# A change to a kernel

A Trainium2 kernel in Tile. Each change is traced through the code before it is run; then its result is given, and at the end why.

## The inputs

From the reference program:

~~~python
D_MODEL = 2048
BATCH = 1
SEQ = 256
DEPTH = 2
N_A = DEPTH // 2
N_B = DEPTH - N_A
POOL_WINDOWS = (2, 4, 8, 16)
N_POOL_GROUPS = len(POOL_WINDOWS)
POOL_GROUP = D_MODEL // N_POOL_GROUPS
N_DIFF_HEADS = D_MODEL // 256
DIFF_HEAD_DIM = D_MODEL // N_DIFF_HEADS // 2
V_HEAD_DIM = 2 * DIFF_HEAD_DIM
ROT_DIM = DIFF_HEAD_DIM // 4
ROPE_THETA = 500000.0
Q_BLOCK = 128
D_FF = -(-8 * D_MODEL // (3 * 256)) * 256
EPS = 1e-6
kernel_name = "yoco_pool_diffattn_hybrid"
_drawn_inputs = setup_inputs
def setup_inputs(seed: int = 0) -> dict:
    key = jax.random.key(seed)
    ks = jax.random.split(key, 20)
    f32 = jnp.float32
    D = D_MODEL
    def gain(k, shape):
        return 1.0 + 0.05 * jax.random.normal(k, shape, f32)
    return {
        "x": jax.random.normal(ks[0], (BATCH, SEQ, D), f32),
        "norm_mix_pre": gain(ks[1], (DEPTH, D)),
        "norm_mix_post": gain(ks[2], (DEPTH, D)),
        "norm_ffn_pre": gain(ks[3], (DEPTH, D)),
        "norm_ffn_post": gain(ks[4], (DEPTH, D)),
        "w_pool": jax.random.normal(ks[5], (N_A, N_POOL_GROUPS, POOL_GROUP, POOL_GROUP), f32) * POOL_GROUP ** -0.5,
        "pool_scale": 1.0 + 0.1 * jax.random.normal(ks[6], (N_A, D), f32),
        "kv_norm": gain(ks[7], (D,)),
        "w_kv": jax.random.normal(ks[8], (D, 2 * D), f32) * D ** -0.5,
        "w_q": jax.random.normal(ks[9], (N_B, D, D), f32) * D ** -0.5,
        "lambda_q1": 0.1 * jax.random.normal(ks[10], (N_B, DIFF_HEAD_DIM), f32),
        "lambda_k1": 0.1 * jax.random.normal(ks[11], (N_B, DIFF_HEAD_DIM), f32),
        "lambda_q2": 0.1 * jax.random.normal(ks[12], (N_B, DIFF_HEAD_DIM), f32),
        "lambda_k2": 0.1 * jax.random.normal(ks[13], (N_B, DIFF_HEAD_DIM), f32),
        "subln_gain": gain(ks[14], (N_B, V_HEAD_DIM)),
        "w_o": jax.random.normal(ks[15], (N_B, D, D), f32) * D ** -0.5,
        "w_ffn_gate": jax.random.normal(ks[16], (DEPTH, D, D_FF), f32) * D ** -0.5,
        "w_ffn_up": jax.random.normal(ks[17], (DEPTH, D, D_FF), f32) * D ** -0.5,
        "w_ffn_down": jax.random.normal(ks[18], (DEPTH, D_FF, D), f32) * D_FF ** -0.5,
    }
def setup_inputs(seed=0):
    import zlib
    import numpy as np
    out = dict(_drawn_inputs(seed))
    spreads = {}
    factors = {}
    for name, (base, spread) in spreads.items():
        noise = np.random.default_rng([zlib.crc32(name.encode()), seed]).standard_normal(out[name].shape)
        drawn = base * np.exp(spread * noise) if base else spread * noise
        out[name] = __import__('jax').numpy.asarray(drawn.astype(out[name].dtype))
    for name, factor in factors.items():
        out[name] = (out[name] * factor).astype(out[name].dtype)
    return out
~~~

## The kernel

This version passes the check below. Parts that the changes do not touch are left out, as marked.

~~~python
import math
from contextlib import ExitStack
import numpy as np
import concourse.bass as bass
import concourse.tile as tile
from concourse import mybir
from concourse.masks import make_identity
from concourse._compat import with_exitstack
F32 = mybir.dt.float32
F32R = mybir.dt.float32r
I32 = mybir.dt.int32
AF = mybir.ActivationFunctionType
ALU = mybir.AluOpType
AX = mybir.AxisListType
PSUM = bass.MemoryType.PSUM
P = 128
D = 2048
S = 256
NT = D // P
DFF = 5632
FT = DFF // P
NH = 8
HD = 128
VD = 256
ROT = 32
CB = 512
KC = 2
AHEAD = 3
RAWS = 11
LEAD = 8
QT = 4
SETS = 4
SLOTS = 68
def seven(i):
    return True
HASTE = 200
WINDOWS = (2, 4, 8, 16)
EPS = 1e-6
SPAN = 144
LAMBDA_INIT = 0.8 - 0.6 * math.exp(-0.3 * 1)
SCALE = HD ** -0.5
MASKED = -1e30
LAM = 5 * NT + 2
NCOL = LAM + 4
RSQRT_SEED = float(0x5F3759DF)
@with_exitstack
def yoco_kernel(ctx: ExitStack, tc: tile.TileContext, ins, out):
    nc = tc.nc
    const = ctx.enter_context(tc.tile_pool(name="const", bufs=1))
    hlp = ctx.enter_context(tc.tile_pool(name="hlp", bufs=SLOTS))
    wp = ctx.enter_context(tc.tile_pool(name="wp", bufs=3))
    tmp = ctx.enter_context(tc.tile_pool(name="tmp", bufs=2))
    tiny = ctx.enter_context(tc.tile_pool(name="tiny", bufs=2))
    dram = ctx.enter_context(tc.tile_pool(name="dram", bufs=1, space=bass.MemoryType.DRAM))
    psm = ctx.enter_context(tc.tile_pool(name="psm", bufs=6, space=PSUM))
    pss = ctx.enter_context(tc.tile_pool(name="pss", bufs=2, space=PSUM))
    count = [0]
    def uid(s):
        count[0] += 1
        return f"{s}_{count[0]}"
    def slot(dtype=F32):
        return hlp.tile([P, 512], dtype, tag="hl", name=uid("hl"))
    def bank():
        return psm.tile([P, 512], F32, tag="mm", name=uid("mm"))
    def side():
        return pss.tile([P, 512], F32, tag="ms", name=uid("ms"))
    def half(tag="h", bufs=4):
        return tmp.tile([P, 256], F32, tag=tag, name=uid(tag), bufs=bufs)
    def small(n, tag, dtype=F32, bufs=2):
        return tiny.tile([P, n], dtype, tag=tag, name=uid(tag), bufs=bufs)
    xrow = [[slot() for _ in range(4)] for _ in range(2)]
    x_in = ins["x"][0]
    for c in range(4):
        for tb in range(2):
            nc.sync.dma_start(xrow[tb][c], x_in[tb * P:(tb + 1) * P, c * CB:(c + 1) * CB])
    band = []
    for i in range(2):
        band.append(slot()[:, :2 * (SPAN + 16)].rearrange("p (g u) -> p g u", g=2))
        nc.sync.dma_start(band[i], ins["band"][:, 2 * i:2 * i + 2, :])
    cols = const.tile([P, NCOL], F32, name="cols")
    nc.gpsimd.dma_start(cols, ins["cols"])
    ident = const.tile([P, P], F32, name="ident")
    make_identity(nc, ident)
    ones = const.tile([P, P], F32, name="ones")
    nc.gpsimd.memset(ones, 1.0)
    eps = const.tile([P, 1], F32, name="eps")
    nc.vector.memset(eps, EPS)
    mask = const.tile([P, 2 * P], F32, name="mask")
# ... lines 89 to 95 left out
    def piece(w, r, c0):
        pieces.append(w[r:r + KC * P, c0:c0 + CB].rearrange("(kt p) n -> p kt n", p=P))
        return len(pieces) - 1
    def plan_block(w, rows, c0):
        for r in range(0, rows, KC * P):
            plan.append(("split", piece(w, r, c0)))
    def plan_plain(w0, c0, w1, c1):
        for r in range(0, D, KC * P):
            for w, c in ((w0, c0), (w1, c1)):
                plan.append(("split", piece(w, r, c)))
    def plan_seven(w, c0, c1):
# ... lines 107 to 109 left out
        def at(r0, c):
            return [piece(w, r0 + i * KC * P, c) for i in range(n)]
# ... lines 112 to 118 left out
        t1 = [("t1", key, i) for i in range(n)]
        early = [("sum", t1[i], b11[i], b12[i], True, False) for i in range(n)]
        early += [("sum", b12[i], b12[i], b22[i], False, False) for i in range(n)]
        place = len(plan)
        for i, e in enumerate(early):
            plan.insert(place - (len(early) - i) - 1, e) if place > 2 * len(early) else plan.append(e)
        t2 = [("sum", b11[i], t1[i], b22[i], False, False) for i in range(n)]
        t4 = [("sum", b21[i], b11[i], b21[i], False, True) for i in range(n)]
        body = []
        body += [("split", b11[i]) for i in range(n)]
# ... lines 129 to 142 left out
    LEFT = (FT - 4 * SETS) // KC
    ORDER = []
# ... lines 145 to 174 left out
    PAIRS = (DFF // CB - 1) // 2
    def plan_ffn(l):
        w_g, w_u = ins["w_ffn_gate"][l], ins["w_ffn_up"][l]
        plan_plain(w_g, 2 * PAIRS * CB, w_u, 2 * PAIRS * CB)
        for i in range(PAIRS):
            for n, w in enumerate((w_g, w_u)):
                if seven(2 * i + n):
                    plan_seven(w, 2 * i * CB, (2 * i + 1) * CB)
                else:
                    plan_plain(w, 2 * i * CB, w, (2 * i + 1) * CB)
        plan_down(ins["w_ffn_down"][l])
# ... lines 186 to 205 left out
    ready = []
# ... lines 207 to 209 left out
    def load_weights(upto):
        while loaded[0] < min(upto, len(by_turn)):
            i = by_turn[loaded[0]]
            raw = wp.tile([P, KC, CB], F32, tag="wr", name=uid("wr"), bufs=RAWS)
            nc.sync.dma_start(raw, pieces[i])
            raws[i] = raw
            loaded[0] += 1
    gate = [None, None]
    def behind(i, ins):
        if gate[i] is not None:
            tc.add_manual_dep(
                ins.ins, gate[i].ins.name,
                mybir.DependencyInfo(mybir.DependencyClass.NoSync, mybir.DependencyReason.DATA), reason="queue")
    def taken(i):
        uses[i] -= 1
        got = raws[i]
        if not uses[i]:
            del raws[i]
        return got
    def stage_weights(upto):
        while len(ready) < upto and staged[0] < len(plan):
            op = plan[staged[0]]
            staged[0] += 1
            for i in (op[1:2] if op[0] == "split" else op[2:4]):
                if isinstance(i, int):
                    load_weights(turns_of[i] + 1)
            if op[0] == "sum":
                _, to, a, b, new, by_dma = op
                if new:
                    raws[to] = wp.tile([P, KC, CB], F32, tag="wr", name=uid("wr"), bufs=RAWS)
                dst, x0, x1 = taken(to), taken(a), taken(b)
                if by_dma:
                    nc.gpsimd.dma_start(dst, x0 if b == to else x1, accum_op=ALU.add)
                else:
                    behind(1, nc.vector.tensor_tensor(out=dst, in0=x0, in1=x1, op=ALU.add))
            else:
                src = taken(op[1])
                wh = wp.tile([P, KC, CB], F32R, tag="wh", name=uid("wh"), bufs=AHEAD + 1)
                wl = wp.tile([P, KC, CB], F32R, tag="wl", name=uid("wl"), bufs=AHEAD + 1)
                behind(0, nc.scalar.copy(wh, src))
                behind(1, nc.vector.tensor_tensor(out=wl, in0=src, in1=wh.bitcast(F32), op=ALU.subtract))
                ready.append((wh, wl))
            load_weights(loaded_for(staged[0]))
    seen = [0]
    met = [0]
    def loaded_for(step):
        while met[0] < step:
            op = plan[met[0]]
            met[0] += 1
            for i in (op[1:2] if op[0] == "split" else op[2:4]):
                if isinstance(i, int):
                    seen[0] = max(seen[0], turns_of[i] + 1)
        return seen[0] + LEAD
    used = [0]
    def take_weights():
        i = used[0]
        used[0] += 1
        got = ready[i]
        ready[i] = None
        return got
    def next_weights():
        stage_weights(used[0] + 1 + AHEAD)
        return take_weights()
    later = []
    def nothing():
        pass
    def run_later(n=1):
        for _ in range(min(n, len(later))):
            later.pop(0)()
    def parts(xs, k, tb):
        if isinstance(xs[k], tuple):
            c = (k % 2) * S + tb * P
            return xs[k][0][:, c:c + P], xs[k][1][:, c:c + P]
        return xs[k][:, tb * P:(tb + 1) * P], xs[k][:, S + tb * P:S + (tb + 1) * P]
    def triple(ps, x, w, j, first, last):
        nc.tensor.matmul(ps, x[0], w[0][:, j, :], start=first, stop=False, skip_group_check=True)
        nc.tensor.matmul(ps, x[0], w[1][:, j, :], start=False, stop=False, skip_group_check=True)
        nc.tensor.matmul(ps, x[1], w[0][:, j, :], start=False, stop=last, skip_group_check=True)
    def group_plain(xs, feed=None, pace=lambda k0: 1, ahead=None):
        ps = [[bank() for _ in range(2)] for _ in range(2)]
        def product(tb, c, k0, w):
            for j in range(KC):
                k = k0 + j
                triple(ps[tb][c], parts(xs, k, tb), w, j, k == 0, k == NT - 1)
# ... lines 294 to 310 left out
        for k0 in range(k1, NT, KC):
            if feed is not None:
                feed(k0)
            for c in range(2):
                w = next_weights()
                for tb in range(2):
                    product(tb, c, k0, w)
                run_later(pace(k0))
        return [[lambda tb=tb, c=c: ps[tb][c] for c in range(2)] for tb in range(2)]
    def group_seven(xs, mix, pace=1):
        x, y = bank(), bank()
        z = v = None
        def product(ps, side_of, first, n=QT):
            for k0 in range(0, n, KC):
                w = next_weights()
                for j in range(KC):
                    triple(ps, side_of(k0 + j), w, j, first and k0 + j == 0, False)
                run_later(pace)
        def keep(ps):
            s = slot()
            with tc.high_priority(offset=HASTE):
                nc.scalar.copy(s, ps)
            return s
        def of(name):
            hi, lo = mix[name]
            return lambda k: (hi[:, k * P:(k + 1) * P], lo[:, k * P:(k + 1) * P])
        product(x, lambda k: parts(xs, k, 0), True)
        u1 = keep(x)
        product(y, lambda k: parts(xs, QT + k, 0), True)
        product(x, of("s2"), False)
        u2 = keep(x)
        z = bank()
        product(z, of("s1"), True)
        d = slot()
        with tc.high_priority(offset=HASTE):
            nc.vector.tensor_tensor(out=d, in0=z, in1=u2, op=ALU.subtract)
        product(x, of("s3"), False)
        u3 = keep(x)
        v = bank()
        product(v, of("s4"), True)
        product(x, lambda k: parts(xs, QT + k, 1), False)
        ps = [[y, v], [x, z]]
        for k0 in range(2 * QT, NT, KC):
            for c in range(2):
                w = next_weights()
                for tb in range(2):
                    for j in range(KC):
                        k = k0 + j
                        triple(ps[tb][c], parts(xs, k, tb), w, j, False, k == NT - 1)
                run_later(pace)
        def sum_of(ps, other, op):
            def get():
                s = slot()
                with tc.high_priority(offset=HASTE):
                    nc.vector.tensor_tensor(out=s, in0=ps, in1=other, op=op)
                return s
            return get
        return [
            [sum_of(y, u1, ALU.add), sum_of(v, d, ALU.add)],
            [lambda: x, sum_of(z, u3, ALU.subtract)],
        ]
    def block_r(xs, done, feed=None, tail=0, ps=None, k_from=0, pace=1):
        fresh = ps is None
        if fresh:
            ps = [bank() for _ in range(2)]
        end = len(xs) - 1
        def product(tb, k0, w):
            for j in range(KC):
                k = k0 + j
                triple(ps[tb], parts(xs, k, tb), w, j, fresh and k == 0, k == end)
        tail *= KC
        for k0 in range(k_from, len(xs) - tail, KC):
            if feed is not None:
                feed(k0)
            w = next_weights()
            for tb in range(2):
                product(tb, k0, w)
            run_later(pace)
        if tail:
            k1 = len(xs) - tail
            ws = []
            stage_weights(used[0] + AHEAD + 1)
            for k0 in range(k1, len(xs), KC):
                if feed is not None:
                    feed(k0)
                ws.append(take_weights())
                product(0, k0, ws[-1])
            done(0, ps[0])
            for i, w in enumerate(ws):
                product(1, k1 + i * KC, w)
                if i + 1 < len(ws):
                    stage_weights(used[0] + i + 1)
            done(1, ps[1])
        else:
            for tb in range(2):
                done(tb, ps[tb])
    def split(dst, src, gain):
        hi, lo = dst[:, :S], dst[:, S:]
        if gain is None:
            i0 = nc.scalar.copy(hi, src)
            i1 = nc.vector.tensor_tensor(out=lo, in0=src, in1=hi.bitcast(F32), op=ALU.subtract)
        else:
            i0 = nc.scalar.mul(hi, src, gain)
            i1 = nc.vector.scalar_tensor_tensor(
                out=lo, in0=src, scalar=gain, in1=hi.bitcast(F32), op0=ALU.mult, op1=ALU.subtract)
        return i0, i1
    def rsqrt(src, scale, base=None, first=False):
        n = src.shape[1]
        a = small(n, "rs_a")
        if base is None:
            nc.vector.tensor_scalar(out=a, in0=src, scalar1=scale, scalar2=EPS, op0=ALU.mult, op1=ALU.add)
        else:
            nc.vector.scalar_tensor_tensor(out=a, in0=src, scalar=scale, in1=base, op0=ALU.mult, op1=ALU.add)
        sd = small(n, "rs_sd")
        i0 = nc.scalar.activation(sd, src, AF.Sqrt, bias=eps if base is None else base, scale=scale)
        y = small(n, "rs_y")
        nc.vector.reciprocal(y, sd)
# ... lines 428 to 436 left out
    def gain_at(c0):
        return lambda k: cols[:, c0 + k:c0 + k + 1]
    mix_pre = [gain_at(0), gain_at(NT)]
    ffn_pre = [gain_at(2 * NT), gain_at(3 * NT)]
    kv_gain = gain_at(4 * NT)
    lam_p = small(2, "lam_p")
    for i in range(2):
        nc.vector.tensor_tensor(
            out=lam_p[:, i:i + 1], in0=cols[:, LAM + 2 * i:LAM + 2 * i + 1],
            in1=cols[:, LAM + 2 * i + 1:LAM + 2 * i + 2], op=ALU.mult)
    ps = side()
    nc.tensor.matmul(ps[:, 0:2], ones, lam_p, start=True, stop=True)
    lam_e = small(2, "lam_e")
    nc.scalar.activation(lam_e, ps[:, 0:2], AF.Exp)
    neg_lam = const.tile([P, 1], F32, name="neg_lam")
    nc.vector.tensor_tensor(out=neg_lam, in0=lam_e[:, 1:2], in1=lam_e[:, 0:1], op=ALU.subtract)
    nc.vector.tensor_scalar(out=neg_lam, in0=neg_lam, scalar1=-LAMBDA_INIT, scalar2=None, op0=ALU.add)
    nc.scalar.activation(small(2, "warm"), lam_e, AF.Sqrt)
    subln = const.tile([P, 2], F32, name="subln")
    nc.vector.tensor_scalar(out=subln, in0=cols[:, 5 * NT:5 * NT + 2], scalar1=1.0 - LAMBDA_INIT, scalar2=None, op0=ALU.mult)
    def on_rows(v):
        rows = [None] * 4
        def load(c):
            if rows[c] is None:
                rows[c] = slot()
            nc.sync.dma_start(rows[c], v[c * CB:(c + 1) * CB].partition_broadcast(P))
        return rows, [lambda c=c: load(c) for c in range(4)]
    def mean_rsqrt(ss, first=False):
        ms = small(1, "ms")
        nc.vector.tensor_reduce(out=ms, in_=ss, axis=AX.X, op=ALU.add)
        return rsqrt(ms, 1.0 / D, None, first)
    def square(src, total):
        nc.scalar.activation(slot(), src, AF.Square, accum_out=total)
    def sums():
        return [small(4, "ss", bufs=4) for _ in range(2)]
    ss = sums()
    for c in range(4):
        square(xrow[0][c], ss[0][:, c:c + 1])
        nc.vector.scalar_tensor_tensor(
            out=slot(), in0=xrow[1][c], scalar=1.0, in1=xrow[1][c], op0=ALU.mult, op1=ALU.mult,
            accum_out=ss[1][:, c:c + 1])
    r = [mean_rsqrt(ss[tb], True) for tb in range(2)]
    bs0, bs1 = [], []
    for i in range(2):
# ... lines 481 to 492 left out
    stage_weights(1)
    scale_rows, loads = on_rows(ins["pool_scale"][0])
    post_rows, more = on_rows(ins["norm_mix_post"][0])
    for i in range(4):
        scale_rows[i], post_rows[i] = slot(), slot()
    loads[0]()
    more[0]()
    xs = [slot(F32R) for _ in range(NT)]
    def windows(k):
        g = k // 4
        ps = side()
        sl = slice((k % 4) * P, (k % 4 + 1) * P)
        nc.tensor.matmul(
            ps[:, :SPAN], xrow[0][g][:, sl], bs0[g], start=True, stop=False, skip_group_check=True)
        nc.tensor.matmul(
            ps[:, P:S], xrow[1][g][:, sl], bs1[g], start=False, stop=True, skip_group_check=True)
        ins = split(xs[k], ps[:, :S], mix_pre[0](k))
        if k == 1:
            gate[:] = ins
    def add(m, r, tb, c, sl=slice(0, CB)):
        return nc.vector.scalar_tensor_tensor(
            out=xrow[tb][c][:, sl], in0=m[tb][c][:, sl], scalar=r[tb],
            in1=xrow[tb][c][:, sl], op0=ALU.mult, op1=ALU.add)
    def residual(m, r, rest, gain, keep=None, full=None):
        xs = [slot(F32R) for _ in range(NT)]
        done = [0]
        def ahead(tb):
            if tb:
                for sl in (slice(0, 256), slice(256, 512)):
                    add(m, r, 1, 0, sl)
            ps = side()
            at = slice(tb * P, (tb + 1) * P)
            for k in range(4):
                nc.tensor.transpose(
                    out=ps[:, k * P:(k + 1) * P], in_=xrow[tb][0][:, k * P:(k + 1) * P], identity=ident)
            for k in range(4):
                hi, lo = xs[k][:, at], xs[k][:, S + tb * P:S + (tb + 1) * P]
                src = ps[:, k * P:(k + 1) * P]
                i0 = nc.scalar.mul(hi, src, gain(k))
                i1 = nc.vector.scalar_tensor_tensor(
                    out=lo, in0=src, scalar=gain(k), in1=hi.bitcast(F32), op0=ALU.mult, op1=ALU.subtract)
                if k == 1:
                    gate[:] = [i0, i1]
            if keep is not None:
                for i in range(2):
                    nc.vector.tensor_copy(
                        keep[i].rearrange("p (j t) -> p j t", j=2)[:, :, at],
                        ps[:, i * S:(i + 1) * S].rearrange("p (j t) -> p j t", j=2))
            for i in range(2 if full is not None else 0):
                if not tb:
                    full.append(slot())
                for j in range(2):
                    nc.scalar.mul(
                        full[i][:, j * S + tb * P:j * S + (tb + 1) * P],
                        ps[:, (2 * i + j) * P:(2 * i + j + 1) * P], gain(2 * i + j))
            if tb:
                behind(1, add(m, r, 0, 1))
                add(m, r, 1, 1)
                done[0] = 2
        def turn(i):
            ps = side()
            for j in range(2):
                k = 2 * i + j
                for tb in range(2):
                    nc.tensor.transpose(
                        out=ps[:, j * S + tb * P:j * S + (tb + 1) * P],
                        in_=xrow[tb][k // 4][:, (k % 4) * P:(k % 4 + 1) * P], identity=ident)
            for j in range(2):
                ins = split(xs[2 * i + j], ps[:, j * S:(j + 1) * S], gain(2 * i + j))
            if i == 0:
                gate[:] = ins
            if keep is not None:
                nc.vector.tensor_copy(keep[i], ps)
            if full is not None and i < QT:
                full.append(slot())
                for j in range(2):
                    nc.scalar.mul(full[i][:, j * S:(j + 1) * S], ps[:, j * S:(j + 1) * S], gain(2 * i + j))
        def feed(k0):
            while done[0] < min(NT // 2, k0 // 2 + 2):
                i = done[0]
                if i == 0:
                    add(m, r, 1, 0, slice(0, 128))
                    add(m, r, 1, 0, slice(128, 256))
                elif i == 1:
                    add(m, r, 1, 0, slice(256, 512))
                if i in (1, 3, 5):
                    c = (i + 1) // 2
                    behind(1, add(m, r, 0, c))
                    add(m, r, 1, c)
                turn(i)
                if i in (1, 2, 3) and rest:
                    behind(1, rest.pop(0)())
                done[0] += 1
        ss2 = sums()
        r_col = []
        def squares(c):
            for tb in range(2):
                square(xrow[tb][c], ss2[tb][:, c:c + 1])
        later[:0] = [nothing, nothing] + [f for c in range(4) for f in (lambda c=c: squares(c), nothing)] + [
            lambda: r_col.extend(mean_rsqrt(ss2[tb]) for tb in range(2)),
        ]
        return xs, feed, r_col, ahead
    def project(blocks, gain_rows, scale_rows=None, feed=None, tail=2, ready=None, sets=None, pool=False):
        m = [[None] * 4 for _ in range(2)]
        ss = sums()
        r = [None, None]
        base = [None, None]
        rest = []
        def finish(c, tb, ps):
            m[tb][c] = slot()
            src = ps
            if scale_rows is not None:
                src = m[tb][c]
                nc.vector.tensor_tensor(out=src, in0=ps, in1=scale_rows[c], op=ALU.mult)
            square(src, ss[tb][:, c:c + 1])
            if c == 2:
                base[tb] = small(1, "base")
                nc.vector.tensor_reduce(out=base[tb], in_=ss[tb][:, :3], axis=AX.X, op=ALU.add)
                nc.vector.tensor_scalar(
                    out=base[tb], in0=base[tb], scalar1=1.0 / D, scalar2=EPS, op0=ALU.mult, op1=ALU.add)
                nc.scalar.activation(small(1, "warm"), base[tb], AF.Sqrt)
            if c == 3:
                r[tb] = rsqrt(ss[tb][:, 3:], 1.0 / D, base[tb], True)
                rest.append(lambda: nc.vector.tensor_tensor(out=m[tb][c], in0=src, in1=gain_rows[c], op=ALU.mult))
                if ready is not None:
                    ready(tb, m, r, rest)
                elif tb == 0:
                    add(m, r, 0, 0)
            else:
                nc.vector.tensor_tensor(out=m[tb][c], in0=src, in1=gain_rows[c], op=ALU.mult)
        if pool:
            for c in range(2):
                block_r(blocks[c], lambda tb, ps: finish(c, tb, ps), lambda k0: feed(c, k0))
            ps = [[bank() for _ in range(2)] for _ in range(2)]
            stage_weights(used[0] + AHEAD + 1)
            ws = []
            def product(tb, c, k0, w):
                xs = blocks[c]
                for j in range(KC):
                    k = k0 + j
                    triple(ps[tb][c - 2], parts(xs, k, tb), w, j, k == 0, k == len(xs) - 1)
            for tb in range(2):
                for c in (2, 3):
                    for k0 in range(0, len(blocks[c]), KC):
                        if tb == 0:
                            feed(c, k0)
                            ws.append(take_weights())
                            product(tb, c, k0, ws[-1])
                        else:
                            product(tb, c, k0, ws.pop(0))
                            if ws:
                                stage_weights(used[0] + 4 - len(ws))
                    finish(c, tb, ps[tb][c - 2])
            return m, r, rest
        if sets is None:
            for c in range(4):
                block_r(blocks[c], lambda tb, ps: finish(c, tb, ps), feed and (lambda k0: feed(c, k0)),
                        tail if c == 3 else 0)
            return m, r, rest
        hs, side_of, loads, midway = sets
        for c in (0, 2):
            loads[c]()
            banks = {}
            def at(name):
                fresh = name not in banks
                if fresh:
                    banks[name] = side() if name == "c" else bank()
                return banks[name], fresh
            home = {"b11": "a", "b21": "y", "t2": "b", "t1": "e", "t3": "c", "b22": "v", "t4": "w"}
            left = iter(range(4 * SETS, FT, KC))
            for step in ORDER:
                if step is None:
                    k0 = next(left)
                    feed(c, k0)
                    w = next_weights()
                    for tb in range(2):
                        for j in range(KC):
                            ps, fresh = at("yw"[tb])
                            triple(ps, parts(hs, k0 + j, tb), w, j, fresh, False)
                else:
                    i, name = step
                    xs = side_of(c, i, name)
                    w = next_weights()
                    for j in range(KC):
                        ps, fresh = at(home[name])
                        triple(ps, xs(j), w, j, fresh, False)
                run_later()
            def total(a, b, op):
                s = slot()
                with tc.high_priority(offset=HASTE):
                    nc.vector.tensor_tensor(out=s, in0=a, in1=b, op=op)
                return s
# ... lines 685 to 689 left out
            u3 = total(banks["c"], u2, ALU.add)
            u2 = None
            loads[c + 1]()
            finish(c, 0, total(banks["y"], u1, ALU.add))
            finish(c, 1, total(banks["w"], u3, ALU.add))
            u1 = None
            ps = [banks["v"], banks["e"]]
            banks.clear()
            if c:
                midway()
            def done(tb, ps):
                finish(c + 1, tb, total(ps, (d, u3)[tb], (ALU.add, ALU.subtract)[tb]))
            block_r(hs, done, lambda k0: feed(c + 1, k0), tail if c else 0, ps, 4 * SETS)
        return m, r, rest
    fed = [0]
    def feed_windows(g, k0):
        if k0 == 0 and g < 3:
            loads[g + 1]()
            more[g + 1]()
        while fed[0] < min(NT, 4 * g + k0 + 4):
            windows(fed[0])
            fed[0] += 1
    m, r, rest = project([xs[4 * g:4 * g + 4] for g in range(4)], post_rows, scale_rows, feed_windows, pool=True)
    def mixes(full):
        n = QT // 2
        made = {}
        def total(name, a, b, op):
            out = made[name] = slot()
            o3 = out.rearrange("p (k t) -> p k t", k=QT)
            for i in range(n):
                nc.vector.tensor_tensor(out=o3[:, 2 * i:2 * i + 2, :], in0=a(i), in1=b(i), op=op)
        def block(half, tb):
            return lambda i: full[half * n + i].rearrange("p (k t) -> p k t", k=2)[:, :, tb * P:(tb + 1) * P]
        def sum_at(name):
            return lambda i: made[name].rearrange("p (k t) -> p k t", k=QT)[:, 2 * i:2 * i + 2, :]
        mix = {}
        def cut(name):
            hi, lo = slot(F32R), slot(F32R)
            nc.scalar.copy(hi, made[name])
            nc.vector.tensor_tensor(out=lo, in0=made[name], in1=hi.bitcast(F32), op=ALU.subtract)
            mix[name] = (hi, lo)
        steps = [
            lambda: total("s1", block(0, 1), block(1, 1), ALU.subtract),
            lambda: total("s2", sum_at("s1"), block(0, 0), ALU.subtract),
            lambda: cut("s2"),
            lambda: total("s4", sum_at("s2"), block(1, 0), ALU.add),
            lambda: cut("s1"),
            lambda: total("s3", block(0, 0), block(0, 1), ALU.subtract),
            lambda: cut("s4"),
            lambda: cut("s3"),
        ]
        return mix, steps
    def put_away():
        rest_at = dram.tile([S, D], F32, tag="rest", name=uid("rest"), bufs=2)
        for tb in range(2):
            for c in range(4):
                nc.gpsimd.dma_start(rest_at[tb * P:(tb + 1) * P, c * CB:(c + 1) * CB], xrow[tb][c])
                xrow[tb][c] = None
        def back():
            for c in range(4):
                for tb in range(2):
                    xrow[tb][c] = slot()
                    nc.gpsimd.dma_start(xrow[tb][c], rest_at[tb * P:(tb + 1) * P, c * CB:(c + 1) * CB])
        return back
    def hidden(xs, feed, r_col, full, ahead):
        ht = [None] * FT
        last = 2 * PAIRS
        back = []
        def turn_block(b, h):
            for i in range(2):
                def turn(i=i):
                    ps = side()
                    for j in range(2):
                        k = 2 * i + j
                        for tb in range(2):
                            nc.tensor.transpose(
                                out=ps[:, j * S + tb * P:j * S + (tb + 1) * P],
                                in_=h[tb][:, k * P:(k + 1) * P], identity=ident)
                    t = ht[4 * b + 2 * i] = slot()
                    nc.scalar.copy(t, ps)
                later.append(turn)
        def gated(src, tb):
            g = slot()
            nc.scalar.activation(g, src, AF.Silu, scale=r_col[tb])
            return g
        def times(src, g, tb):
            h = slot()
            nc.vector.scalar_tensor_tensor(
                out=h, in0=src, scalar=r_col[tb], in1=g, op0=ALU.mult, op1=ALU.mult)
            return h
        mix, steps = mixes(full)
        later.extend(steps)
        hs = [None] * FT
        mixed = [{} for _ in range(SETS)]
        def cut(hi, lo, src):
            nc.scalar.copy(hi, src)
            nc.vector.tensor_tensor(out=lo, in0=src, in1=hi.bitcast(F32), op=ALU.subtract)
        def ht_at(k):
            while ht[k] is None:
                run_later()
            return ht[k]
        def split_hidden(k):
            if hs[k] is None:
                hi, lo = slot(F32R), slot(F32R)
                cut(hi, lo, ht_at(k))
                hs[k] = hs[k + 1] = (hi, lo)
                if k >= 4 * SETS:
                    ht[k] = None
# ... lines 798 to 813 left out
        def set_sums(i):
# ... lines 815 to 819 left out
            def half_of(t, n):
                return t[:, n * S:(n + 1) * S].rearrange("p (k t) -> p k t", k=2)
# ... lines 822 to 829 left out
            cut(hi23, lo23, g)
            hi, lo = made.pop("s1")
            cut(hi[:, S:], lo[:, S:], f[:, :S])
            cut(both[:, :S], both[:, S:], f[:, S:])
            def half_pair(hi, lo, a, b):
                return lambda j: (hi[:, a + j * P:a + (j + 1) * P], lo[:, b + j * P:b + (j + 1) * P])
            made["t2"] = half_pair(hi23, lo23, 0, 0)
            made["t3"] = half_pair(hi23, lo23, S, S)
            made["b22"] = half_pair(both, both, 0, S)
        def side_of(c, i, name):
            if not c:
                if name == "b11":
                    set_blocks(i)
                elif name == "b21":
                    set_sums(i)
                elif name == "t3" and i + 1 < SETS:
                    set_blocks(i + 1)
            got = mixed[i][name]
            if c and name == "t4":
                mixed[i].clear()
            return got
        def feed_hidden(c, k0):
            if not c:
                for k in range(k0, min(FT, k0 + 2 * KC), 2):
                    split_hidden(k)
        def ahead_of_down():
            set_blocks(0)
            split_hidden(4 * SETS)
        out = group_plain(xs, feed, lambda k0: 2 if k0 >= NT // 2 else 1, ahead)
        while not r_col:
            run_later()
        g = [gated(out[tb][0](), tb) for tb in range(2)]
        h = [times(out[tb][1](), g[tb], tb) for tb in range(2)]
        later.append(lambda: back.append(put_away()))
        turn_block(last, h)
        for i in range(PAIRS):
            g = None
            for n in range(2):
                if i == PAIRS - 1 and n == 1:
                    later.extend([nothing] * 16 + [ahead_of_down])
                if seven(2 * i + n):
                    while len(mix) < 4:
                        run_later()
                    out = group_seven(xs, mix)
                else:
                    out = group_plain(xs)
                if n == 0:
                    g = [[None, None], [None, None]]
                    for c in range(2):
                        for tb in range(2):
                            g[tb][c] = gated(out[tb][c](), tb)
                else:
                    for c in range(2):
                        h = [times(out[tb][c](), g[tb][c], tb) for tb in range(2)]
                        turn_block(2 * i + c, h)
        while not back:
            run_later()
        return hs, side_of, feed_hidden, back[0]
    full = []
    xs, feed, r_col, ahead = residual(m, r, rest, ffn_pre[0], full=full)
    hs, side_of, feed_hidden, back = hidden(xs, feed, r_col, full, ahead)
    xs = full = None
    post_rows, loads = on_rows(ins["norm_ffn_post"][0])
    m, r, rest = project(None, post_rows, feed=feed_hidden, sets=(hs, side_of, loads, back))
    xt = [slot() for _ in range(NT // 2)]
    xs, feed, r_col, ahead = residual(m, r, rest, kv_gain, xt)
    xq = [slot(F32R) for _ in range(NT)]
    full_q = []
    def part_of(k):
        return xt[k // 2][:, (k % 2) * S:(k % 2 + 1) * S]
    def fill(i):
        full_q.append(slot())
        for j in range(2):
            nc.scalar.mul(full_q[i][:, j * S:(j + 1) * S], part_of(2 * i + j), mix_pre[1](2 * i + j))
    rope = slot()[:, :4 * ROT].rearrange("p (b a d) -> p b a d", b=2, a=2)
    nc.scalar.dma_start(rope, ins["rope"].rearrange("(b p) a d -> p b a d", p=P))
    def rotated(src, tb):
        row = slot()
        nc.scalar.mul(row, src, r_col[tb])
        top = row.rearrange("p (h d) -> p h d", h=CB // HD)[:, :, :ROT]
        sw = half()[:, :CB // HD * ROT].rearrange("p (h d) -> p h d", h=CB // HD)
        n = ROT // 2
        for to, at in ((slice(0, n), slice(n, ROT)), (slice(n, ROT), slice(0, n))):
            nc.vector.tensor_tensor(
                out=sw[:, :, to], in0=top[:, :, at],
                in1=rope[:, tb, 1, to].unsqueeze(1).to_broadcast([P, CB // HD, n]), op=ALU.mult)
        nc.vector.tensor_tensor(
            out=top, in0=top, in1=rope[:, tb, 0, :].unsqueeze(1).to_broadcast([P, CB // HD, ROT]), op=ALU.mult)
        nc.vector.tensor_tensor(out=top, in0=top, in1=sw, op=ALU.add)
        return row
    def head_of(row, i):
        ps = side()
        for j in range(2):
            for tb in range(2):
                nc.tensor.transpose(
                    out=ps[:, j * S + tb * P:j * S + (tb + 1) * P],
                    in_=row[tb][:, (2 * i + j) * P:(2 * i + j + 1) * P], identity=ident)
        pair = slot()
        nc.scalar.copy(pair, ps)
        return pair
    keys = [None] * NH
    back = []
    def key(h, row, i):
        keys[h] = head_of(row, i)
    mix_q, steps = mixes(full_q)
    for c in range(2):
        if c == 0:
            got = group_plain(xs, feed, lambda k0: 2 if k0 >= NT // 2 else 1, ahead)
            while not r_col:
                run_later()
        else:
            got = group_plain(xs, None, lambda k0: 2)
        for b in range(2):
            row = [rotated(got[tb][b](), tb) for tb in range(2)]
            for i in range(2):
                later.append(lambda h=4 * c + 2 * b + i, row=row, i=i: key(h, row, i))
        if c == 0:
            later.append(lambda: back.append(put_away()))
            for k in range(NT):
                later.append(lambda k=k: split(xq[k], part_of(k), mix_pre[1](k)))
                if k < NT // 2 and k % 2:
                    later.append(lambda i=k // 2: fill(i))
            later.extend(steps)
    attn = [None] * NH
    def softmax(h, q):
        k = keys[h]
        at = []
        for qb in range(2):
            nk = (qb + 1) * P
            sc_ps = side()
            for j in range(2):
                nc.tensor.matmul(
                    sc_ps[:, j * nk:(j + 1) * nk], q[:, j * S + qb * P:j * S + (qb + 1) * P],
                    k[:, j * S:j * S + nk], start=True, stop=True)
            sc = slot()
            sc3 = sc[:, :2 * nk].rearrange("p (j k) -> p j k", j=2)
            nc.vector.scalar_tensor_tensor(
                out=sc3, in0=sc_ps[:, :2 * nk].rearrange("p (j k) -> p j k", j=2), scalar=SCALE,
                in1=mask[:, 2 * P - nk:].unsqueeze(1).to_broadcast([P, 2, nk]), op0=ALU.mult, op1=ALU.add)
            top = small(2, "sm_max")
            nc.vector.tensor_reduce(out=top, in_=sc3, axis=AX.X, op=ALU.max, negate=True)
            tot = small(2, "sm_sum")
            for j in range(2):
                nc.scalar.activation(
                    sc3[:, j, :], sc3[:, j, :], AF.Exp, bias=top[:, j:j + 1], accum_out=tot[:, j:j + 1])
            rec = small(2, "sm_rec")
            nc.vector.reciprocal(rec, tot)
            nc.vector.tensor_tensor(out=rec[:, 1:2], in0=rec[:, 1:2], in1=neg_lam, op=ALU.mult)
            a = half()
            nc.vector.tensor_scalar(
                out=a[:, :nk], in0=sc3[:, 0, :], scalar1=rec[:, 0:1], scalar2=None, op0=ALU.mult)
            nc.vector.scalar_tensor_tensor(
                out=a[:, :nk], in0=sc3[:, 1, :], scalar=rec[:, 1:2], in1=a[:, :nk], op0=ALU.mult, op1=ALU.add)
            at.append(a)
        attn[h] = at
    a_t = [None] * NH
    def turn(h):
        at = attn[h]
        ps = side()
        for i, (qb, kb) in enumerate(((0, 0), (1, 0), (1, 1))):
            nc.tensor.transpose(
                out=ps[:, i * P:(i + 1) * P], in_=at[qb][:, kb * P:(kb + 1) * P], identity=ident)
        a_t[h] = slot()
        nc.scalar.copy(a_t[h][:, :3 * P], ps[:, :3 * P])
    for c in range(2):
        while len(mix_q) < 4 or None in keys[:4 * c]:
            run_later()
        got = group_seven(xq, mix_q)
        for b in range(2):
            row = [rotated(got[tb][b](), tb) for tb in range(2)]
            for i in range(2):
                q = []
                h = 4 * c + 2 * b + i
                later.extend([
                    lambda q=q, row=row, i=i: q.append(head_of(row, i)), nothing,
                    lambda q=q, h=h: softmax(h, q.pop()), nothing,
                    lambda h=h: turn(h),
                ])
    xo = [slot(F32R) for _ in range(NT)]
    o_row = [None] * NH
    def values(h, v):
        hc = slice((h % 2) * VD, (h % 2 + 1) * VD)
        a = a_t[h]
        ps = side()
        nc.tensor.matmul(ps[:, :VD], a[:, 0:P], v[0][:, hc], start=True, stop=True)
        nc.tensor.matmul(ps[:, VD:], a[:, P:2 * P], v[0][:, hc], start=True, stop=False)
        nc.tensor.matmul(ps[:, VD:], a[:, 2 * P:3 * P], v[1][:, hc], start=False, stop=True)
        so = small(2, "o_ss")
        for qb in range(2):
            j = half()
            nc.scalar.activation(j, ps[:, qb * VD:(qb + 1) * VD], AF.Square, accum_out=so[:, qb:qb + 1])
        r = rsqrt(so, 1.0 / VD)
        o = o_row[h] = slot()
        for qb in range(2):
            nc.scalar.mul(o[:, qb * VD:(qb + 1) * VD], ps[:, qb * VD:(qb + 1) * VD], r[:, qb:qb + 1])
    def outputs(h):
        o = o_row[h]
        ps = side()
        for vb in range(2):
            for qb in range(2):
                nc.tensor.transpose(
                    out=ps[:, vb * S + qb * P:vb * S + (qb + 1) * P],
                    in_=o[:, qb * VD + vb * P:qb * VD + (vb + 1) * P], identity=ident)
        for vb in range(2):
            split(xo[2 * h + vb], ps[:, vb * S:(vb + 1) * S], subln[:, vb:vb + 1])
    post_rows, loads = on_rows(ins["norm_mix_post"][1])
    later.extend(loads)
    for b in range(4):
        v = [slot() for _ in range(2)]
        block_r(xs, lambda tb, ps: nc.scalar.mul(v[tb], ps, r_col[tb]), pace=2 if b else 1)
        hs = [2 * b, 2 * b + 1]
        vals = [lambda h=h, v=v: values(h, v) for h in hs]
        outs = [lambda h=h: outputs(h) for h in hs]
        steps = [vals[0], nothing, vals[1], outs[0], nothing, outs[1]]
        if b < 2:
            later[:0] = steps
        else:
            later.extend(steps)
    back[0]()
    m, r, rest = project([xo] * 4, post_rows, tail=4)
    full = []
    xs, feed, r_col, ahead = residual(m, r, rest, ffn_pre[1], full=full)
    hs, side_of, feed_hidden, back = hidden(xs, feed, r_col, full, ahead)
    xs = full = None
    def store(tb, m, r, rest):
        for c in range(4):
            if c == 3:
                rest.pop()()
            add(m, r, tb, c)
            nc.sync.dma_start(out[0, tb * P:(tb + 1) * P, c * CB:(c + 1) * CB], xrow[tb][c])
    post_rows, loads = on_rows(ins["norm_ffn_post"][1])
    project(None, post_rows, feed=feed_hidden, tail=AHEAD + 1, ready=store, sets=(hs, side_of, loads, back))
_ROWS = ["norm_mix_post", "norm_ffn_post", "pool_scale"]
_COLS = [
    "norm_mix_pre", "norm_ffn_pre", "kv_norm", "subln_gain", "lambda_q1", "lambda_k1", "lambda_q2", "lambda_k2",
]
_WEIGHTS = ["w_pool", "w_kv", "w_q", "w_o", "w_ffn_gate", "w_ffn_up", "w_ffn_down"]
# ... lines 1067 to 1088 left out
def kernel(**inputs):
    import concourse.bacc as bacc
    from concourse.bass_utils import run_bass_kernel_spmd
    nc = bacc.Bacc("TRN2", target_bir_lowering=False, num_devices=1, dynamic_dma_scratch_size=2048)
    arrays, aps = {}, {}
    given = {n: inputs[n] for n in ["x"] + _ROWS + _WEIGHTS}
    given["cols"] = np.concatenate([np.asarray(inputs[n]).reshape(-1, P) for n in _COLS]).T
    for name, a in {**given, **_tables()}.items():
        a = np.ascontiguousarray(a)
        arrays[f"in_{name}"] = a
        aps[name] = nc.dram_tensor(f"in_{name}", a.shape, mybir.dt.from_np(a.dtype), kind="ExternalInput").ap()
    out = nc.dram_tensor("out_0", (1, S, D), F32, kind="ExternalOutput").ap()
# ... lines 1101 to 1105 left out
~~~

## The check

Each version is built for the chip and then run in the instruction-level simulator with its race detector on. The run must end, and the outputs must be finite and agree with the reference within bounds. A version can fail by a data race, a semaphore race, a deadlock, NaN or inf, wrong values, a read of memory that it has not written, or a refusal by the build. The simulator fills memory that was never written with NaN and refuses most reads of bytes that still belong to an earlier tile. Tile gives a tile its slot at its first write; tiles of one tag take their slots in the order in which the code first writes them, while other ready work may be reordered; a deadlock over slots is found when the kernel is built.

## Change 1, to the kernel above

~~~diff
--- before.py
+++ after.py
@@ -72,7 +72,7 @@
     x_in = ins["x"][0]
     for c in range(4):
         for tb in range(2):
-            nc.sync.dma_start(xrow[tb][c], x_in[tb * P:(tb + 1) * P, c * CB:(c + 1) * CB])
+            (nc.sync, nc.scalar)[tb].dma_start(xrow[tb][c], x_in[tb * P:(tb + 1) * P, c * CB:(c + 1) * CB])
     band = []
     for i in range(2):
         band.append(slot()[:, :2 * (SPAN + 16)].rearrange("p (g u) -> p g u", g=2))
@@ -369,7 +369,7 @@
             [sum_of(y, u1, ALU.add), sum_of(v, d, ALU.add)],
             [lambda: x, sum_of(z, u3, ALU.subtract)],
         ]
-    def block_r(xs, done, feed=None, tail=0, ps=None, k_from=0, pace=1):
+    def block_r(xs, done, feed=None, tail=0, ps=None, k_from=0, pace=1, hold=None):
         fresh = ps is None
         if fresh:
             ps = [bank() for _ in range(2)]
@@ -400,7 +400,10 @@
                 product(1, k1 + i * KC, w)
                 if i + 1 < len(ws):
                     stage_weights(used[0] + i + 1)
-            done(1, ps[1])
+            if hold is None:
+                done(1, ps[1])
+            else:
+                hold.append(lambda: done(1, ps[1]))
         else:
             for tb in range(2):
                 done(tb, ps[tb])
@@ -451,6 +454,9 @@
     neg_lam = const.tile([P, 1], F32, name="neg_lam")
     nc.vector.tensor_tensor(out=neg_lam, in0=lam_e[:, 1:2], in1=lam_e[:, 0:1], op=ALU.subtract)
     nc.vector.tensor_scalar(out=neg_lam, in0=neg_lam, scalar1=-LAMBDA_INIT, scalar2=None, op0=ALU.add)
+    idle = side()
+    for _ in range(18):
+        nc.tensor.matmul(idle[:, :P], ones, ident, start=True, stop=True)
     nc.scalar.activation(small(2, "warm"), lam_e, AF.Sqrt)
     subln = const.tile([P, 2], F32, name="subln")
     nc.vector.tensor_scalar(out=subln, in0=cols[:, 5 * NT:5 * NT + 2], scalar1=1.0 - LAMBDA_INIT, scalar2=None, op0=ALU.mult)
@@ -513,7 +519,7 @@
         return nc.vector.scalar_tensor_tensor(
             out=xrow[tb][c][:, sl], in0=m[tb][c][:, sl], scalar=r[tb],
             in1=xrow[tb][c][:, sl], op0=ALU.mult, op1=ALU.add)
-    def residual(m, r, rest, gain, keep=None, full=None):
+    def residual(m, r, rest, gain, hold, keep=None, full=None):
         xs = [slot(F32R) for _ in range(NT)]
         done = [0]
         def ahead(tb):
@@ -549,6 +555,9 @@
                 behind(1, add(m, r, 0, 1))
                 add(m, r, 1, 1)
                 done[0] = 2
+            else:
+                for f in hold:
+                    f()
         def turn(i):
             ps = side()
             for j in range(2):
@@ -592,7 +601,7 @@
             lambda: r_col.extend(mean_rsqrt(ss2[tb]) for tb in range(2)),
         ]
         return xs, feed, r_col, ahead
-    def project(blocks, gain_rows, scale_rows=None, feed=None, tail=2, ready=None, sets=None, pool=False):
+    def project(blocks, gain_rows, scale_rows=None, feed=None, tail=2, ready=None, sets=None, pool=False, hold=None):
         m = [[None] * 4 for _ in range(2)]
         ss = sums()
         r = [None, None]
@@ -642,12 +651,15 @@
                             product(tb, c, k0, ws.pop(0))
                             if ws:
                                 stage_weights(used[0] + 4 - len(ws))
-                    finish(c, tb, ps[tb][c - 2])
+                    if tb == 0:
+                        finish(c, tb, ps[tb][c - 2])
+                    else:
+                        finish(c, 1, ps[1][c - 2])
             return m, r, rest
         if sets is None:
             for c in range(4):
                 block_r(blocks[c], lambda tb, ps: finish(c, tb, ps), feed and (lambda k0: feed(c, k0)),
-                        tail if c == 3 else 0)
+                        tail if c == 3 else 0, hold=hold)
             return m, r, rest
         hs, side_of, loads, midway = sets
         for c in (0, 2):
@@ -699,7 +711,7 @@
                 midway()
             def done(tb, ps):
                 finish(c + 1, tb, total(ps, (d, u3)[tb], (ALU.add, ALU.subtract)[tb]))
-            block_r(hs, done, lambda k0: feed(c + 1, k0), tail if c else 0, ps, 4 * SETS)
+            block_r(hs, done, lambda k0: feed(c + 1, k0), tail if c else 0, ps, 4 * SETS, hold=hold)
         return m, r, rest
     fed = [0]
     def feed_windows(g, k0):
@@ -709,7 +721,8 @@
         while fed[0] < min(NT, 4 * g + k0 + 4):
             windows(fed[0])
             fed[0] += 1
-    m, r, rest = project([xs[4 * g:4 * g + 4] for g in range(4)], post_rows, scale_rows, feed_windows, pool=True)
+    hold = []
+    m, r, rest = project([xs[4 * g:4 * g + 4] for g in range(4)], post_rows, scale_rows, feed_windows, pool=True, hold=hold)
     def mixes(full):
         n = QT // 2
         made = {}
@@ -886,13 +899,15 @@
             run_later()
         return hs, side_of, feed_hidden, back[0]
     full = []
-    xs, feed, r_col, ahead = residual(m, r, rest, ffn_pre[0], full=full)
+    xs, feed, r_col, ahead = residual(m, r, rest, ffn_pre[0], hold, full=full)
     hs, side_of, feed_hidden, back = hidden(xs, feed, r_col, full, ahead)
     xs = full = None
     post_rows, loads = on_rows(ins["norm_ffn_post"][0])
-    m, r, rest = project(None, post_rows, feed=feed_hidden, sets=(hs, side_of, loads, back))
+    hold = []
+    m, r, rest = project(
+        None, post_rows, feed=feed_hidden, tail=4, sets=(hs, side_of, loads, back), hold=hold)
     xt = [slot() for _ in range(NT // 2)]
-    xs, feed, r_col, ahead = residual(m, r, rest, kv_gain, xt)
+    xs, feed, r_col, ahead = residual(m, r, rest, kv_gain, hold, xt)
     xq = [slot(F32R) for _ in range(NT)]
     full_q = []
     def part_of(k):
@@ -995,16 +1010,19 @@
         while len(mix_q) < 4 or None in keys[:4 * c]:
             run_later()
         got = group_seven(xq, mix_q)
+        to_q, to_a, to_t = [], [], []
         for b in range(2):
             row = [rotated(got[tb][b](), tb) for tb in range(2)]
             for i in range(2):
                 q = []
                 h = 4 * c + 2 * b + i
-                later.extend([
-                    lambda q=q, row=row, i=i: q.append(head_of(row, i)), nothing,
-                    lambda q=q, h=h: softmax(h, q.pop()), nothing,
-                    lambda h=h: turn(h),
-                ])
+                to_q.append(lambda q=q, row=row, i=i: q.append(head_of(row, i)))
+                to_a.append(lambda q=q, h=h: softmax(h, q.pop()))
+                to_t.append(lambda h=h: turn(h))
+        later.extend([
+            to_q[0], to_q[1], nothing, to_a[0], to_q[2], nothing, to_a[1], to_q[3], nothing, to_a[2],
+            to_t[0], nothing, to_a[3], to_t[1], nothing, to_t[2], nothing, nothing, to_t[3],
+        ])
     xo = [slot(F32R) for _ in range(NT)]
     o_row = [None] * NH
     def values(h, v):
@@ -1046,9 +1064,10 @@
         else:
             later.extend(steps)
     back[0]()
-    m, r, rest = project([xo] * 4, post_rows, tail=4)
+    hold = []
+    m, r, rest = project([xo] * 4, post_rows, tail=4, hold=hold)
     full = []
-    xs, feed, r_col, ahead = residual(m, r, rest, ffn_pre[1], full=full)
+    xs, feed, r_col, ahead = residual(m, r, rest, ffn_pre[1], hold, full=full)
     hs, side_of, feed_hidden, back = hidden(xs, feed, r_col, full, ahead)
     xs = full = None
     def store(tb, m, r, rest):
~~~

### Trace

1. The hunks in order.
- Input load: `xrow[1][c]` moves to the `nc.scalar` queue; tag `hl`.
- `block_r`: new `hold`; in the tail branch `done(1, ps[1])` may be stored, which keeps an `mm` bank open.
- `idle = side()`: one `ms` PSUM tile, 18 matmuls of `ones` and `ident` into `idle[:, :P]`.
- `residual`: new positional `hold`, run at the end of `ahead(0)`.
- `project`: new `hold`; the pool branch's `finish` call is rewritten; `hold` goes to both `block_r` calls outside the pool branch.
- Call sites: three `hold = []`; the first FFN-down project gets `tail=4`.
- Query loop: the `later` list changes from 20 entries (per head: q, nothing, softmax, nothing, turn) to 19 staggered entries. Tags `h`, `ms`, `hl`, `sm_*`.

2. Load on the scalar queue. ACT may issue a DMA (the Trainium skill's DMA page lists SP and ACT as HWDGE issuers), and this is a plain fp32 copy. The readers `square(xrow[0][c], ...)`, the `scalar_tensor_tensor` on `xrow[1][c]` and the matmuls read tracked tiles, so the waits are generated. Closed.

3. `idle`. `ones` comes from `nc.gpsimd.memset` and `ident` from `make_identity`, both before. Output is 128 fp32 columns, within one bank, and every matmul has `start=True, stop=True`. The `ms` tag has 2 slots: the lambda `ps` and `idle`. The first `windows` tile takes the slot freed after the `Exp` read. `idle` has no reader, but its accessors are all PE matmuls that finish. Closed.

4. The pool project. `hold` is not used there; `finish(c, 1, ps[1][c - 2])` equals the old call, since `tb` is only 0 or 1. `hold` stays empty and `ahead(0)` runs nothing extra. Closed.

5. Held closure, `[xo] * 4` project. Only c = 3 has a tail, so one lambda is stored. It closes over `block_r`'s own `done` and `ps`. The outer lambda `lambda tb, ps: finish(c, tb, ps)` reads `c` late; after the loop `c` is 3, the right value. `finish(3, 1, ...)` sets `r[1]`, `m[1][3]` and appends to `rest`. The `ahead(1)` branch reads `r[1]` through `add(m, r, 1, 0, sl)`. Is it after `ahead(0)`? The calls are in the left-out part of `group_plain`; `ahead(1)` also relies on `full` having been filled by `if not tb: full.append(slot())`, so 0 comes first. `rest` gets two entries and `feed` pops at i = 2 and 3. Closed.

6. Held closure, first FFN-down. `done` reads `c`, `d`, `u3` late: `finish(c + 1, ...)` with c = 2 gives 3, and `u3` is the second trip's value, not reassigned afterwards. Banks: the `v` and `e` homes are open, and the next `group_plain` asks for 4 more, total 6 = `bufs=6`. Slots of `hl` at that point are roughly 23 (8 `xrow`, 7 `m`, one gain row, `u3`, 4 `xs`, 2 `xt`) of 68. Closed.

7. `tail=4` there. k runs 16..34, then 36..42, four weight pairs. `stage_weights(used[0] + AHEAD + 1)` stages 4, and `wh`/`wl` have 4 buffers. After each `product(1, ...)` one pair is free and `stage_weights(used[0] + i + 1)` stages one. Closed.

8. `later` in the query loop, python side. Each lambda binds `q`, `row`, `h`, `i` as defaults. Each `to_q` precedes its `to_a`, and each `to_a` its `to_t`. All names are set before use. Closed for Python order; the buffers remain.

9. Tag `h`: `def half(tag="h", bufs=4)`. `softmax(h)` makes two (`a = half()` per qb), whose last readers are the transposes of `turn(h)`. The new list has `to_a[0]`, `to_a[1]`, `to_a[2]`, then `to_t[0]`. At `to_a[2]`, 4 halves are live and a fifth is asked for while its release stands later in code. Does that alone stop? During c = 1's `group_seven` these are run: the `sc_ps` tiles of `to_a[2]` are read by a vector op writing `sc`, not a half, so both `ms` slots come free. `turn(0)`'s `ps` can then be written, its transposes read the first head's halves, and they are released. The `sm_*` tags need two tiles for the two qb values, and have two. Ready work can pass the blocked write, so this place alone can resolve.

10. The same list at the value loop. How many entries remain when it starts? `group_seven` calls `run_later` 7 * 2 + 4 * 2 = 22 times; c = 0's 19 entries are consumed in c = 1's call. Leftovers before c = 0 are the four keys and at most a few more, under 22, because the `while len(mix_q) < 4` loop drains through the last mix step. So `later` holds c = 1's 19 entries, then 4 loads.

11. b = 0: `block_r(xs, ..., pace=1)` with 16 k values makes 8 trips, running entries 0..7: `to_q[0]`, `to_q[1]`, nothing, `to_a[0]`, `to_q[2]`, nothing, `to_a[1]`, `to_q[3]`. For c = 1 these are heads 4..7. Softmax of heads 4 and 5 has written 2 + 2 = 4 halves. Neither `turn(4)` nor `turn(5)` has been traced.

12. Then `if b < 2: later[:0] = steps` puts `values(0)`, nothing, `values(1)`, `outputs(0)`, nothing, `outputs(1)` in front. b = 1 runs 16 entries: those six, then nothing, `to_a[2]` (head 6), `to_t[0]` (turn 4).

13. `values(0)`: `ps = side()`, three matmuls, then `j = half()` and `nc.scalar.activation(j, ps..., AF.Square, ...)`. `j` is the fifth half. It waits for a half of head 4, whose last reader is in `turn(4)`.
Can `turn(4)` pass, as in step 9? Its `ps = side()` is an `ms` tile, and first writes of one tag keep code order. Before it stand the tiles of `values(0)`, `values(1)`, `outputs(0)`, `outputs(1)` and two `sc_ps` of head 6. The `values(0)` tile is released only after the blocked Square and the `nc.scalar.mul(o..., r...)` which needs `so` from that Square. `values(1)` is the same. Both `ms` slots are then held, `outputs(0)` has no slot, and `turn(4)` stands behind it.
The cycle is: Square of `values(0)` → half of head 4 → transposes of `turn(4)` → `ms` slot → release of `values(0)`'s `ps` → the Square.

14. Control with the old list: 8 entries were q4, nothing, a4, nothing, t4, q5, nothing, a5. Only head 5's two halves were live with their turn outstanding, so `values(0)` got its two `j` tiles, freed after the Square. The count agrees with `bufs=4` in the passing version. The new list holds all four.

15. Weighing. Steps 2 to 8 close and step 9 can resolve by reordering. Step 13 is a closed circle over tags `h` and `ms`, independent of timing, since both tags keep first-write order. No refusal by a hardware rule and no wrong value precedes it, as slots are assigned while building. The forecast is a deadlock over slots found when the kernel is built.

Verdict before the run: it deadlocks (chance of passing: 4 in 100).

### Result

The version deadlocked.

~~~text
DeadlockException: Deadlock detected!
Tile h_2099_8694 (needed by I-8695, InstActivation from kernel.py::1038) is waiting for a slot of tag 'h' of pool 'tmp' (bufs=4); all of that tag's slots are held by h_2055_8528, h_2061_8544, h_2078_8621, h_2084_8637.
Tile wh_2308_9473 (needed by I-9475, InstTensorCopy from kernel.py::249) is waiting for a slot of tag 'wh' of pool 'wp' (bufs=4); all of that tag's slots are held by wh_2273_9355, wh_2276_9373, wh_2279_9391, wh_2294_9431.
Tile wr_2331_9564 (needed by I-9565, InstDMACopy from kernel.py::214) is waiting for a slot of tag 'wr' of pool 'wp' (bufs=11); all of that tag's slots are held by wr_2250_9245, wr_2265_9296, wr_2269_9323, wr_2272_9341, wr_2275_9359, wr_2278_9377, wr_2281_9395, wr_2296_9435, wr_2310_9477, wr_2313_9495, wr_2327_9537.
If the tiles on a line above must be live at the same time, raise bufs= for their tag or give some of them another tag.
  line 1120, in kernel: with tile.TileContext(nc) as tc:
~~~

## Trying a fix

Step 13 found it: `h_2099_8694` is the Square scratch `j`, and the four holders are the halves of heads 4 and 5. The `wh` and `wr` lines likely follow from it. A repair needs scratch outside `h`; `o`, allocated anyway, can serve without adding a buffer.

~~~diff
--- before.py
+++ after.py
@@ -1034,9 +1034,9 @@
         nc.tensor.matmul(ps[:, VD:], a[:, 2 * P:3 * P], v[1][:, hc], start=False, stop=True)
         so = small(2, "o_ss")
+        o = o_row[h] = slot()
         for qb in range(2):
-            j = half()
-            nc.scalar.activation(j, ps[:, qb * VD:(qb + 1) * VD], AF.Square, accum_out=so[:, qb:qb + 1])
+            nc.scalar.activation(
+                o[:, qb * VD:(qb + 1) * VD], ps[:, qb * VD:(qb + 1) * VD], AF.Square, accum_out=so[:, qb:qb + 1])
         r = rsqrt(so, 1.0 / VD)
-        o = o_row[h] = slot()
         for qb in range(2):
             nc.scalar.mul(o[:, qb * VD:(qb + 1) * VD], ps[:, qb * VD:(qb + 1) * VD], r[:, qb:qb + 1])
~~~

`values` no longer needs `h`, so its `ms` tiles are released and `turn(4)` can run. Head 6 still asks for a fifth half before `turn(4)`, but in the order that heads 0 to 3 already passed. `o` takes its `hl` slot earlier, with the same order and count, and `nc.scalar.mul` overwrites the squares. The later held project could hide another fault; its six `mm` banks fit, so passing is likely. Chance of passing: 85 in 100.

The patched version passed the check.

The diff shows that `values` no longer needs an `h` tile, and the pass confirms that head 6's fifth half resolves by reordering; the patched version was not run on a chip. The patch cures the fault and keeps the staggered list whole. The try is too strict in "A repair needs scratch outside `h`": the message also offers a larger `bufs=`, which was not tried, and the old list passed with the scratch in `h`. `o` takes its `hl` slot before `rsqrt` instead of after it. It adds no new wait to `nc.scalar.mul`, which already followed the Squares through `r`.

## Why change 1 failed

The deciding rule is the one stated under the check: tiles of one tag are first written in code order, so `turn(4)` may not take an `ms` slot ahead of the `values` tiles put in front of it. Before the change, the per-head list issued a head's turn before the next head's softmax, which left two of the four halves free for that Square.

On a chip. The build stops while the instructions are being ordered, so no program exists and nothing reaches a chip.

The trace in hindsight. The forecast of the trace was right, and step 13 decided it, from the counts of steps 10 to 12.

Step 6 is false in "the `v` and `e` homes are open" and "total 6". `done(0, ps[0])` already read the `v` bank through `total` before the second half of the tail, so the held call keeps one bank, and 1 + 4 gives 5. The conclusion stands. In the `[xo] * 4` project the total is 6, since there `src` is the bank itself and the `rest` entries read it later.

Step 7 is inexact about the staging: the call before the tail adds one pair to the three already staged, and `if i + 1 < len(ws)` stages one after each of the first three `product(1, ...)` calls and none after the fourth. Its conclusion stands.

Step 5 (the order of the `ahead` calls) leaned on the left-out part of `group_plain`; the patched version's pass settles the held `finish` calls. Step 9's claim is borne out too: the Square that waited comes later in code order than every half of heads 0 to 3, so that earlier place did resolve.

To carry over. When a deferred work list is reordered so that producers move ahead of their releasing consumers, count the live tiles of each tag at every point where other work comes between the two, whether it is put into the list or traced directly. Then check whether the releasing step also needs a tile of a second tag whose slots that work holds or must write first.
